# A change to a kernel

A Trainium2 kernel in raw Bass. Each change is traced through the code before it is run; then its result is given, and at the end why.

## The inputs

From the reference program:

~~~python
D_MODEL = 1024
BATCH = 1
SEQ = 512
DEPTH = 1
CTX_LEN = 256
GRID_W = 64
NORM_EPS = 1e-6
RW_HEAD = 64
RW_HEADS = D_MODEL // RW_HEAD
RW_DIM = RW_HEADS * RW_HEAD
RW_DECAY_LORA = 64
RW_AAA_LORA = 64
RW_GATE_LORA = 128
RW_GN_EPS = 64e-5
RW_COLS = 3 * RW_DIM + 2 * RW_DECAY_LORA + 2 * RW_AAA_LORA + RW_GATE_LORA
RW_SPLITS = (RW_DIM, 2 * RW_DIM, 3 * RW_DIM, 3 * RW_DIM + 2 * RW_DECAY_LORA, 3 * RW_DIM + 2 * RW_DECAY_LORA + 2 * RW_AAA_LORA)
SSM_DIM = 2 * D_MODEL
SSM_HEAD = 64
SSM_HEADS = SSM_DIM // SSM_HEAD
SSM_GROUPS = 4
SSM_HPG = SSM_HEADS // SSM_GROUPS
SSM_STATE = 128
SSM_CONV = 5
SSM_CHUNK = 128
SSM_BC = SSM_GROUPS * SSM_STATE
SSM_CONV_DIM = SSM_DIM + 2 * SSM_BC
SSM_COLS = SSM_DIM + SSM_CONV_DIM + 2 * SSM_HEADS
GATE_COLS = 2 * D_MODEL
N_IN = RW_COLS + SSM_COLS + GATE_COLS
IN_SPLITS = (RW_COLS, RW_COLS + SSM_COLS)
N_EXPERTS = 16
EXPERT_FF = 1024
EC_CAPACITY = 2
F32 = jnp.float32
RET_HEADS = 4
RET_DK = 128
GDN_HEADS = 4
GDN_DK = 128
def setup_inputs(seed=0):
    out = dict(first_inputs(seed))
    for name, value in second_inputs(seed + 1).items():
        if name != "x":
            out[name + "_2"] = value
    return out
def setup_inputs(seed=0):
    import zlib
    import numpy as np
    out = dict(_drawn_inputs(seed))
    spreads = {}
    factors = {'norm2_post': 7.26,
     'rw_w2': 2.853,
     'rw_a0': 2.948,
     'rw_ln_w': 5.894,
     'rw_ln_b': 4.918,
     'ssm_conv_b': 2.711,
     'ssm_d': 4.277,
     'ssm_norm': 3.924,
     'mod_b_2': 3.171,
     'norm_mix_w_2': 6.648,
     'gdn_a_log_2': 3.306,
     'gdn_norm_w_2': 8.0,
     'norm_ffn_w_2': 4.952,
     'b_group_2': 7.866,
     'b_router_2': 27.464}
    for name, (base, spread) in spreads.items():
        noise = np.random.default_rng([zlib.crc32(name.encode()), seed]).standard_normal(out[name].shape)
        drawn = base * np.exp(spread * noise) if base else spread * noise
        out[name] = jnp.asarray(drawn.astype(out[name].dtype))
    for name, factor in factors.items():
        out[name] = (out[name] * factor).astype(out[name].dtype)
    return out
~~~

## The kernel

This version passes the check below. Parts that the changes do not touch are left out, as marked.

~~~python
from contextlib import ExitStack, contextmanager
import numpy as np
import concourse.bass as bass
from concourse import mybir
F32 = mybir.dt.float32
U32 = mybir.dt.uint32
ALU = mybir.AluOpType
ACT = mybir.ActivationFunctionType
AX = mybir.AxisListType
P = 128
D = 1024
KC = D // P
SEQ, CTX = 512, 256
NT = CTX + SEQ
# ... lines 15 to 19 left out
RW_NCH = NT // RW_C
RW_CC = CTX // RW_C
# ... lines 22 to 49 left out
def constants():
    i = np.arange(P)
    row, col = i[:, None], i[None, :]
    same = row // RW_C == col // RW_C
# ... lines 54 to 62 left out
    parts["chunk_start"] = np.broadcast_to((np.arange(NT) % RW_C != 0) * 1.0, (P, NT))
# ... lines 64 to 68 left out
    at, where = 0, {}
# ... lines 70 to 73 left out
def level_masks():
    i = np.arange(P)
    row, col = i[:, None], i[None, :]
# ... lines 77 to 82 left out
    where = {name: (P * n, P * n + P) for n, name in enumerate(parts)}
# ... lines 84 to 90 left out
def shift(dve, link, ps, bank, dst, mu0, mu1, rest, with_ctx):
    streams = [(dst[:, CTX:NT], ps[:, bank, :], SEQ)] if with_ctx else [(dst, ps[:, bank, :], SEQ)]
    if with_ctx:
        streams.append((dst[:, 0:CTX], ps[:, bank + 1, 0:CTX], CTX))
# ... lines 95 to 98 left out
def opening(nc, consts, cs, a, hT, xw, xa, xg, ahead):
    NTT, NB, NM = NT // P, 4, 2
    cst = lambda name: consts[:, WHERE[name][0]:WHERE[name][1]]
    tile = lambda t: slice(P * t, P * t + P)
    halves = lambda k: ((slice(CTX, NT), 0), (slice(0, CTX), 1))
    with ExitStack() as keep:
# ... lines 105 to 107 left out
        bias, g = sb("op_bias", [P, 2 * KC]), sb("op_g", [P, KC])
# ... lines 109 to 112 left out
        mus, rest, pre = sb("op_mu", [P, 3, 2]), sb("op_rest", [P, 3]), sb("op_pre", [P, 2, NT])
        ps = keep.enter_context(nc.psum_tensor("op_ps", [P, 8, 512], F32, allow_name_mangling=True))
        tbank = lambda t, h: 2 * (t % 2) + h
        with stage(nc) as (s, block, _):
# ... lines 117 to 119 left out
            def _(sp):
                sp.dma_start(craw[:, :, :], a["cvec"]).then_inc(s.c_in, 16)
                sp.dma_start(consts[:, :], a["consts"]).then_inc(s.consts_in, 16)
                for j in range(NB):
                    if j == NB - 1:
                        sp.dma_start(bias[:, :], a["ada_cols"]).then_inc(s.cols_in, 16)
                        sp.dma_start(g[:, :], a["norm1_pre"]).then_inc(s.cols_in, 16)
                    sp.dma_start(modw[:, j, :, :], a["ada"][j]).then_inc(slab_in[j], 16)
                    for t in range(2 * j, min(2 * j + 2, NTT)):
                        src = a["ctx"][tile(t), :] if t < CTX // P else a["x"][tile(t - CTX // P), :]
                        sp.dma_start(x[:, t, :], src).then_inc(x_in[t], 16)
# ... lines 131 to 135 left out
            def _(pe):
# ... lines 137 to 157 left out
                def lora(b):
# ... lines 159 to 165 left out
                    for k in range(KC):
                        if b == 0:
                            pe.wait_ge((s.scaled_by_dve, s.scaled_by_act)[k % 2], k // 2 + 1)
                        pe.matmul(ps[:, bank, :], w[:, k, tile(b)], hT[:, k, CTX:NT], start=k == 0, stop=k == KC - 1)
                    for k in range(KC):
                        mm = pe.matmul(ps[:, bank + 1, 0:CTX], w[:, k, tile(b)], hT[:, k, 0:CTX], start=k == 0, stop=k == KC - 1)
# ... lines 172 to 184 left out
            def _(act):
# ... lines 186 to 208 left out
                for k in range(1, KC, 2):
# ... lines 210 to 213 left out
                    for cols, m in halves(k):
                        ins = act.activation(hT[:, k, cols], hT[:, k, cols], ACT.Identity, bias=mods[:, k, m:m + 1], scale=a1[:, k, m:m + 1])
                    ins.then_inc(s.scaled_by_act, 1)
                act.wait_ge(s.shifted, 1)
                act.activation(xw, pre[:, 0, :], ACT.Tanh).then_inc(s.activated, 1)
                act.wait_ge(s.shifted, 3)
                act.activation(xg, pre[:, 1, :], ACT.Sigmoid)
            @block.vector
            def _(dve):
# ... lines 223 to 257 left out
                link(dve.tensor_tensor(mods[:, :, :], ps[:, 4, 0:2 * KC * NM].rearrange("p (k m) -> p k m", m=NM), free_copies(bias[:, :], NM), ALU.add))
# ... lines 259 to 269 left out
                for b in range(3):
# ... lines 271 to 273 left out
                    dst = xa if b == 1 else pre[:, b // 2, :]
                    shift(dve, link, ps, 2 * (b % 2), dst, mus[:, b, 0:1], mus[:, b, 1:2], rest[:, b:b + 1], True)
                    dve.sem_inc(s.shifted, 1)
def rwkv(nc, cst, hT, xw, xa, xg, w, slabs, lora, pars, ya_dram, mods):
# ... lines 278 to 280 left out
    MU, W0, A0, KK, KA, RK, LNW, LNB = 0, 6, 8, 10, 11, 12, 13, 14
# ... lines 282 to 285 left out
    rows = lambda h: slice(64 * h, 64 * h + 64)
# ... lines 287 to 293 left out
    with ExitStack() as keep:
        sb = lambda name, shape: keep.enter_context(nc.sbuf_tensor(name, shape, F32))
        lws = sb("rw_lw", [P, 2, 2, P])
# ... lines 297 to 300 left out
        kc, vc, rc = sb("rw_k", [P, NT]), sb("rw_v", [P, NT]), sb("rw_r", [P, SEQ])
        kk, qq, ee, e1 = (sb(f"rw_{n}", [P, NT]) for n in ("kk", "q", "e", "e1"))
        sgs, aas = sb("rw_sg", [P, 2, NT]), sb("rw_a", [P, 2, NT])
# ... lines 304 to 320 left out
        t1 = tk[:, 12:16, :, 192:256].rearrange("p u h n -> p (u h) n")
        t2 = tk[:, 0:4, :, 192:256].rearrange("p u h n -> p (u h) n")
        cond = sb("rw_cond", [P, KC, 32])
        mw = sb("rw_mod_w", [P, SLOTS, 4 * MW])
        mrow = sb("rw_mod_row", [P, MW])
        ps = keep.enter_context(nc.psum_tensor("rw_ps", [P, 8, 512], F32))
# ... lines 327 to 333 stand in the diff
        product_bank = lambda q: 4 if q else NEAR[0]
        halved = lambda a: a.rearrange("p (d u) n -> p d u n", d=2)
        mod_stores = [(0, 0, 2, 0, 320, 0), (1, 0, 2, 0, 192, 320), (1, 2, 3, 192, 320, 512), (2, 2, 3, 0, 320, 640), (3, 2, 3, 0, 320, 960)]
        NMOD = 16 * len(mod_stores)
        def mod_parts(c):
            for g, r0, r1, lo, hi, at in mod_stores:
                m, first = (mod_a, (c + 4) * 512 + at) if at < 512 else (mod_b, c * 768 + at - 512)
                yield mrow[32 * g + r0:32 * g + r1, lo:hi], m[1][:, first:first + hi - lo].broadcast_to([r1 - r0, hi - lo]), m[2][0:r1 - r0, first:first + hi - lo]
        with stage(nc) as (s, block, _):
# ... lines 343 to 347 left out
            def _(sp):
                def next_pair(p):
# ... lines 350 to 352 left out
                    sp.dma_start(lws[:, p % 2, :, :], lora[p, :, 0:2, :]).then_inc(lora_in[p % 2], 16)
# ... lines 354 to 361 left out
                def mod_bias(c):
# ... lines 363 to 366 left out
                    for row, bias, _ in mod_parts(c):
                        sp.dma_start(row, bias).then_inc(s.mod_bias, 16)
# ... lines 369 to 406 left out
                    pool.memset(xb[:, :, :].rearrange("p i c -> p (i c)")[:, 0:1024:33], -1.0).then_inc(s.xb_set, 1)
            @block.tensor
            def _(pe):
                where = {(1, 0): ps[:, 0, :], (1, 1): ps[:, 3, 0:256], (2, 0): ps[:, 1, :], (2, 1): ps[:, 3, 256:512], (0, 0): ps[:, 2, :]}
                def project_part(j, part, k0, k1):
                    for k in range(k0, k1):
                        tokens = hT[:, k, CTX:NT] if part == 0 else hT[:, k, 0:CTX]
# ... lines 414 to 424 stand in the diff
                        mm = pe.matmul(ps[:, 0, 2 * t:2 * t + 2], e1[:, P * t:P * t + P], halves[:, 0:P:64], start=True, stop=True)
                    mm.then_inc(s.kk_summed, 1)
                def kk_spread(p):
                    pe.wait_ge(s.norm_wide, p + 1)
                    for t in range(6):
                        out = ps[:, 3, P * t:P * t + P] if t < 2 else ps[:, 0, P * (t - 2):P * (t - 2) + P]
                        mm = pe.transpose(out, kk[:, P * t:P * t + P], ident)
# ... lines 432 to 440 left out
                def near(c, d):
                    pe.wait_ge(s.filled, 2 * c + d + 1)
                    left, right = (kr, bk) if d else (bk, kr)
                    for u in range(RW_NCH * d, RW_NCH * d + RW_NCH):
                        for h in range(2):
                            mm = pe.matmul(ps[rows(h), NEAR[u // 8], cols(u % 8)], left[rows(h), u, 0:64], right[rows(h), u, 0:64], start=True, stop=True)
                        if u % 8 == 7:
                            mm.then_inc(s.near_done, 1)
                def turn_y(c):
                    pe.wait_ge(s.normed, c + 1)
                    for x in range(8):
                        for h in range(2):
                            r = rows(h)
                            mm = pe.matmul(ps[r, YT, cols(x)], t1[r, x, :], ident[r, r], start=True, stop=True)
                    mm.then_inc(s.y_turned, 1)
                def turn_v(c):
                    if c:
                        pe.wait_ge(state_ready[0], 10 * c)
                    for x in range(RW_NCH):
                        for h in range(2):
                            mm = pe.matmul(ps[rows(h), 6 + x // 8, cols(x % 8)], vc[rows(h), cols(x)], fold[rows(h), :], start=True, stop=True)
                    mm.then_inc(s.v_turned, 1)
                def keys(c, q):
# ... lines 464 to 470 left out
                    for x in range(4):
                        for h in range(2):
                            u = 4 * q + x
                            mm = pe.matmul(ps[rows(h), product_bank(q), P * x:P * x + n], bk[rows(h), u, 64:P], kr[rows(h), u, 0:n], start=True, stop=True)
                    mm.then_inc(s.products, 1)
                    if not is_ctx(q):
                        for x in range(4):
                            for h in range(2):
                                u = 4 * q + x
                                mm = pe.matmul(ps[rows(h), 5, cols(x)], bk[rows(h), u, 0:64], kr[rows(h), u, 64:P], start=True, stop=True)
# ... lines 481 to 485 left out
                    for side in range(2):
                        for x in range(4):
                            for h in range(2):
                                pe.matmul(ps[rows(h), 6, cols(2 * x + side)], bk[rows(h), 4 * q + x, cols(side)], fold[rows(h), :], start=True, stop=True)
                    for x in range(4):
                        for h in range(2):
                            mm = pe.matmul(ps[rows(h), 7, cols(4 * (q % 2) + x)], kr[rows(h), 4 * q + x, 0:64], fold[rows(h), :], start=True, stop=True)
                    mm.then_inc(s.tokens, 1)
                def value_part(c):
                    pe.wait_ge(s.masked, 10 * c + 10)
                    pe.wait_ge(s.tokens_kept, 6 * c + 6)
                    for g in range(3):
                        for u in range(8 * g, 8 * g + 8):
                            for h in range(2):
                                mm = pe.matmul(ps[rows(h), 4 + g, cols(u % 8)], tk[rows(h), u, 1, 0:64], tk[rows(h), u, 1, 64:P], start=True, stop=True)
# ... lines 501 to 522 left out
                def wu(c, q):
                    if q >= 2:
                        pe.wait_ge(s.wu_kept, 6 * c + q - 1)
                    for x in range(4):
                        for h in range(2):
                            u = 4 * q + x
                            mm = pe.matmul(ps[rows(h), 4 + q % 2, P * x:P * x + P], xt[rows(h), u, :], kx[rows(h), u, :], start=True, stop=True)
                    mm.then_inc(s.wu_done, 1)
                def mr(c, q):
# ... lines 532 to 535 left out
                    for x in range(4):
                        u = 4 * q + x
                        for h in range(2):
                            mm = pe.matmul(ps[rows(h), 6 + q % 2, P * x:P * x + n], tk[rows(h), u, 0, 0:64], tk[rows(h), u, 0, P:P + n], start=True, stop=True)
                    mm.then_inc(s.mr_done, 1)
                def new_part(c):
                    for g in range(3):
                        if g == 2:
                            pe.wait_ge(s.mr_kept, 6 * c + 5)
                        for u in range(8 * g, 8 * g + 8):
                            for side in range(2):
                                for h in range(2):
                                    mm = pe.matmul(ps[rows(h), 4 + g, cols(u % 8)], tk[rows(h), u, side, P:192], tk[rows(h), u, side, 64:P], start=side == 0, stop=side == 1)
                        mm.then_inc(s.n_done, 1)
                def scan_step(c, step):
                    for d in range(2):
# ... lines 552 to 554 left out
                        if step + 1 < RW_NCH:
                            for h in range(2):
                                mm = pe.matmul(ps[rows(h), SCAN[d], 0:64], tk[rows(h), u, 0, 0:64], state(d, step)[rows(h), :], start=True, stop=True)
                            mm.then_inc(scan_done[d], 1)
                        if step <= 8:
                            v = RW_NCH * d + step - 1 + RW_CC
                            for side in range(2):
                                for h in range(2):
                                    pe.matmul(ps[rows(h), Y, cols(step - 1)], tk[rows(h), v, side, 192:256], tk[rows(h), v, side, 64:P],
                                              start=step == 1 and d == 0 and side == 0, stop=False, skip_group_check=True)
                        if step >= RW_CC:
                            end = step == RW_NCH - 1 and d == 1
                            for h in range(2):
                                mm = pe.matmul(ps[rows(h), Y, cols(order[d][step] - RW_CC)], tk[rows(h), u, 1, 0:64], state(d, step)[rows(h), :],
# ... lines 569 to 571 left out
                for c in range(-1, PAIRS):
# ... lines 573 to 584 left out
                    if prep:
# ... lines 586 to 594 left out
                        lora_products(p, 0)
                    if core:
                        keys(c, 1)
                    if prep:
                        project_part(1, 0, 3, 6)
                        pe.wait_ge(s.gates, 4 * p + 2)
                        lora_products(p, 1)
                    if core:
                        keys(c, 2)
                    if prep:
                        project_part(1, 0, 6, 8)
                        pe.wait_ge(s.gates, 4 * p + 4)
# ... lines 607 to 655 left out
                    if core:
# ... lines 657 to 659 left out
                        pe.matmul(ps[:, GATE, :], gw[:, :], xg[:, CTX:NT], start=True, stop=True).then_inc(s.gate_done, 1)
                    if prep:
                        pe.wait_ge(s.kk_done, p + 1)
                    for step in range(1, RW_NCH):
                        if core:
                            scan_step(c, step)
                        if prep and step <= 4:
                            project_part(2, 1, 2 * step - 2, 2 * step)
                turn_y(LAST)
# ... lines 669 to 680 stand in the diff
                def factors(p, d):
                    act.wait_ge(s.exponents, 2 * p + d + 1)
                    if d == 0:
                        act.wait_ge(s.kk_summed, p + 1)
                        act.activation(e1[:, :], qq[:, :], ACT.Exp, scale=-KAPPA).then_inc(s.first_exp, 1)
                    else:
                        act.activation(e1[:, :], ee[:, :], ACT.Exp, scale=KAPPA).then_inc(s.first_exp, 1)
# ... lines 688 to 710 left out
                for c in range(-1, PAIRS):
                    core, p = c >= 0, c + 1
                    prep = p < PAIRS
                    par = pars2[:, p % 2, :]
                    if core:
# ... lines 716 to 718 left out
                        turned = chunks(ps[:, 6:8, :].rearrange("p b n -> p (b n)")[:, 0:NT])
# ... lines 720 to 728 left out
                    if prep:
                        act.wait_ge(par_in[p % 2], 16 * (p // 2) + 16)
                        act.wait_ge(s.rest_ready, p + 1)
                        gates(p, 0)
                    if core:
                        keep_tokens(c, 1)
                    if prep:
                        gates(p, 1)
# ... lines 737 to 739 left out
                    if prep:
                        centre(p, 1, 0, kc[:, CTX:NT], ps[:, 0, :])
                        centre(p, 1, 1, kc[:, 0:CTX], ps[:, 3, 0:256])
# ... lines 743 to 757 left out
                    if prep:
                        act.wait_ge(s.shifted_k, p + 1)
                        act.activation(e1[:, :], kc[:, :], ACT.Square, scale=par[:, KK:KK + 1]).then_inc(s.kk_squared, 1)
# ... lines 761 to 784 left out
                    if prep:
                        factors(p, 1)
                        act.activation(half[:, :, :], half[:, :, :], ACT.Exp, scale=-KAPPA).then_inc(s.halved, 1)
                        centre(p, 2, 0, vc[:, CTX:NT], ps[:, 1, :])
                        centre(p, 2, 1, vc[:, 0:CTX], ps[:, 3, 256:512])
                deviation(LAST)
            @block.vector
            def _(dve):
# ... lines 793 to 820 left out
                            mask(c, j // 5)
                    dve.transpose(by_row[:, :, :].rearrange("p u c -> p c u"), xb[:, :, :].rearrange("p i c -> p c i")).then_inc(s.turned, 1)
                    dve.transpose(by_col[:, :, :].rearrange("p u i -> p i u"), xb[:, :, :]).then_inc(s.turned, 1)
                def neighbours(p, j, part, dst, u, n):
                    dve.wait_ge(s.named(f"centred{j}{part}"), p + 1)
                    par = pars2[:, p % 2, :]
# ... lines 827 to 833 stand in the diff
                    link(dve.tensor_scalar(half[:, d, :], q3[:, :, RW_C - 1], 0.5, None, ALU.mult))
                    link(dve.tensor_tensor(q3, q3, free_copies(half[:, d, :], RW_C), ALU.subtract))
# ... lines 836 to 842 stand in the diff
                    link(dve.scalar_tensor_tensor(aa, aa, 1.0, kc[:, :], ALU.add, ALU.mult))
                    if d == 0:
                        dve.tensor_copy(ksum[:, :], aa[:, CTX:NT]).then_inc(s.ksum_started, 1)
                    else:
                        dve.wait_ge(s.ksum_started, p + 1)
                        link(dve.tensor_tensor(ksum[:, :], ksum[:, :], aa[:, CTX:NT], ALU.add))
                def fill(p, d):
# ... lines 850 to 854 left out
                    dve.tensor_tensor(bk[:, u, 0:64], token_cut(sgs[:, d, :]), token_cut(bf[:, :]), ALU.mult)
                    dve.tensor_tensor(bk[:, u, 64:P], token_cut(aas[:, d, :]), token_cut(bf[:, :]), ALU.mult)
# ... lines 857 to 870 left out
                for c in range(-1, PAIRS):
                    core, p = c >= 0, c + 1
                    prep = p < PAIRS
                    par = pars2[:, p % 2, :]
                    if prep:
                        dve.wait_ge(par_in[p % 2], 16 * (p // 2) + 16)
                        link(dve.tensor_tensor(rest[:, :], par[:, 0:6:2], par[:, 1:6:2], ALU.add))
                        dve.tensor_scalar(rest[:, :], rest[:, :], -1.0, 1.0, ALU.mult, ALU.add).then_inc(s.rest_ready, 1)
                    if core:
                        dve.wait_ge(s.bonus_done, c + 1)
                        dve.tensor_tensor(t2, chunks(ps[:, 3, :]), chunks(vc[:, CTX:NT]), ALU.mult).then_inc(s.bonus_kept, 1)
                        substitute(c)
                    if prep:
                        neighbours(p, 1, 0, kc[:, CTX:NT], ps[:, 0, :], SEQ)
                        neighbours(p, 1, 1, kc[:, 0:CTX], ps[:, 3, 0:256], CTX)
# ... lines 886 to 902 left out
                    if prep:
# ... lines 904 to 906 left out
                        dve.scalar_tensor_tensor(kk[:, CTX:NT], kc[:, CTX:NT], par[:, KK:KK + 1], ps[:, 0, :], ALU.mult, ALU.mult)
                        dve.scalar_tensor_tensor(kk[:, 0:CTX], kc[:, 0:CTX], par[:, KK:KK + 1], ps[:, 3, 0:256], ALU.mult, ALU.mult).then_inc(s.kk_done, 1)
# ... lines 909 to 933 left out
                    if prep:
                        neighbours(p, 2, 0, vc[:, CTX:NT], ps[:, 1, :], SEQ)
# ... lines 936 to 938 left out
                    if prep:
                        neighbours(p, 2, 1, vc[:, 0:CTX], ps[:, 3, 256:512], CTX)
# ... lines 941 to 957 left out
                    if prep:
# ... lines 959 to 965 left out
                        dve.scalar_tensor_tensor(ksum[:, :], ksum[:, :], par[:, RK:RK + 1], rc[:, :], ALU.mult, ALU.mult).then_inc(s.prepared, 1)
# ... lines 967 to 979 left out
SSM_H, SSM_G, SSM_C = 32, 4, 128
HPG = SSM_H // SSM_G
NCH = NT // SSM_C
CCH = CTX // SSM_C
GW = HPG * 64
# ... lines 985 to 1004 left out
def ssm_branch(nc, cst, hT, hTp, dt_slab, dt_bias, a_log, tok, ssq, blocks, z_slabs, pars, dcoef, gains, yb_dram, cum_dram, w, wz, gate_slabs):
# ... lines 1006 to 1008 left out
    A, B, T, ST, YI, IN = (0, 1), 2, 3, (4, 5), 6, 7
# ... lines 1010 to 1013 left out
    with ExitStack() as keep:
        sb = lambda name, shape: keep.enter_context(nc.sbuf_tensor(name, shape, F32))
        par = sb("sg_par", [P, SSM_G, 36])
        dco = sb("sg_dco", [P, SSM_G * HPG])
        gain = sb("sg_gain", [P, SSM_G, 4])
        acc = sb("sg_acc", [P, 2, NT])
        xc = sb("sg_xc", [P, 2, NT])
# ... lines 1021 to 1026 left out
        xw = sb("sg_xw", [P, 2, GW])
# ... lines 1028 to 1035 left out
        ps = keep.enter_context(nc.psum_tensor("sg_ps", [P, 8, 512], F32))
        DT, CUM, ACROSS = 4, (5, 6), (7, 4)
        wdt = zs[:, 0, :].rearrange("p (k n) -> p k n", k=KC)
        bias, alog = zs[:, 1, 0:64], zs[:, 1, 64:128]
# ... lines 1040 to 1043 left out
        with stage(nc) as (s, block, _):
# ... lines 1045 to 1049 left out
            def _(sp):
# ... lines 1051 to 1066 left out
                sp.dma_start(bias, dt_bias.broadcast_to([P, 64])).then_inc(s.rows_in, 16)
# ... lines 1068 to 1070 left out
                sp.dma_start(par[:, :, :], pars.rearrange("g p b n -> p g (b n)")).then_inc(s.par_in, 16)
# ... lines 1072 to 1104 left out
            def _(pool):
                for k in range(KC):
                    rows = hT[:, k, CTX:NT].rearrange("p (r w) -> p w r", w=64)
                    pool.tensor_copy(hTp[:, k, :].rearrange("p (w r) -> p w r", w=64), rows).then_inc(s.permuted, 1)
                pool.memset(ssq[:, :], 0.0).then_inc(s.ssq_zero, 1)
            @block.tensor
            def _(pe):
# ... lines 1112 to 1137 left out
                def context(p, j):
# ... lines 1139 to 1141 left out
                    for k in range(KC):
                        mm = pe.matmul(ps[:, B, 0:CTX], w[:, j, k, :], hT[:, k, 0:CTX], start=k == 0, stop=k == KC - 1)
                    mm.then_inc(s.ctx_done, 1)
                def turn(p, j, part):
                    at = 11 * p
                    if j == 1:
                        pe.wait_ge(s.silu, 6 * p + 2)
                        pe.wait_ge(s.turn_kept, 10 * p + 2)
                        for c in range(nl):
                            mm = pe.matmul(ps[:, T, P * c:P * c + P], bt[:, CTX + P * c:CTX + P * c + P], ct[:, p % 2, P * c:P * c + P], start=True, stop=True)
                        mm.then_inc(s.turned, 1)
                        return
                    src = bt if j == 0 else xc[:, j % 2, :]
# ... lines 1155 to 1160 left out
                    for i, c in enumerate(range(CCH, NCH) if part == 0 else range(CCH)):
                        mm = pe.transpose(ps[:, T, P * i:P * i + P], src[:, P * c:P * c + P], cst("ident"))
# ... lines 1163 to 1173 left out
                def recur(c, n):
# ... lines 1175 to 1185 left out
                    if step + 1 < NCH:
# ... lines 1187 to 1189 left out
                        pe.matmul(ps[:, ST[d], :], btok[:, c % 2, ch, :], xw[:, n % 2, :], start=True, stop=True).then_inc(st_done[d], 1)
# ... lines 1191 to 1240 left out
            def _(act):
                def decay(m):
                    g, (c, d, q) = m // 16, item(m % 16)
                    act.wait_ge(cum_in[m % RING], 16 * (m // RING) + 16)
                    for h in range(4):
                        here = kern[:, m % RING, P * h:P * h + P]
                        own = rates(g, 2, d, c + CCH)[:, 4 * q + h:4 * q + h + 1]
                        act.activation(here, here, ACT.Relu, bias=own, scale=-1.0).then_inc(s.clamped, 1)
                    act.wait_ge(s.clamped, 4 * m + 4)
                    act.activation(kern[:, m % RING, :], kern[:, m % RING, :], ACT.Exp, scale=-1.0).then_inc(s.decayed, 1)
                def silu(p, j):
                    b = ORDER[j]
                    act.wait_ge(s.convolved, 6 * p + j + 1)
                    bias = par[:, p, 6 * b + 5:6 * b + 6]
# ... lines 1255 to 1262 left out
                    if b == 5:
                        act.activation(ct[:, p % 2, :], acc[:, j % 2, CTX:NT], ACT.Silu, bias=bias).then_inc(s.silu, 1)
                    else:
                        dst = bt if b == 4 else xc[:, j % 2, :]
                        act.activation(dst, acc[:, j % 2, :], ACT.Silu, bias=bias).then_inc(s.silu, 1)
                def keep_turn(p, j, part):
# ... lines 1269 to 1271 left out
                    src = ps[:, T, 0:P * count].rearrange("p (c n) -> p c n", n=P)
                    if j == 0:
                        act.copy(btok[:, p % 2, chunks, :], src).then_inc(s.turn_kept, 1)
                    else:
                        act.copy(x[:, p % 2, chunks, P * (j - 2):P * (j - 2) + P], src).then_inc(s.turn_kept, 1)
# ... lines 1277 to 1282 left out
                def keep_rows(c, chunk):
# ... lines 1284 to 1290 left out
                    for b in range(4):
                        dst = ybt[:, b, :].rearrange("p (r w) -> p w r", w=64)[:, 16 * chunk:16 * chunk + 16, :]
                        src = ps[:, bank, P * b:P * b + P].rearrange("p (w r) -> p w r", r=8)
                        ins = act.activation(dst, src, ACT.Copy, scale=gain[:, c, b:b + 1])
# ... lines 1295 to 1335 left out
            def _(dve):
                link = linker(dve, s.dve_link)
                def taps(p, j, out, src, n):
                    b = ORDER[j]
                    tap = lambda i: par[:, p, 6 * b + i:6 * b + i + 1]
                    link(dve.tensor_scalar(out, src, tap(2), None, ALU.mult))
                    for i in (0, 1, 3, 4):
                        lo, hi = max(0, 2 - i), min(n, n + 2 - i)
                        link(dve.scalar_tensor_tensor(out[:, lo:hi], src[:, lo + i - 2:hi + i - 2], tap(i), out[:, lo:hi], ALU.mult, ALU.add))
                def conv_latent(p, j):
# ... lines 1346 to 1349 left out
                    taps(p, j, acc[:, j % 2, CTX:NT], ps[:, A[j % 2], :], SEQ)
# ... lines 1351 to 1353 left out
                def conv_context(p, j):
                    dve.wait_ge(s.ctx_done, 5 * p + j - (j > 1) + 1)
                    taps(p, j, acc[:, j % 2, 0:CTX], ps[:, B, 0:CTX], CTX)
# ... lines 1357 to 1364 left out
                def weigh_state(c, n):
                    step, d = n // 2, n % 2
                    ch = steps[d][step]
                    dve.tensor_tensor(by_head(xw[:, n % 2, :]), by_head(x[:, c % 2, ch, :]), free_copies(rates(c, 5, d, ch), 64), ALU.mult).then_inc(s.xw_ready, 1)
# ... lines 1369 to 1403 left out
                def step_sizes():
                    dve.wait_ge(s.rows_in, 32)
                    dve.wait_ge(s.dt_product, 2)
                    link(dve.tensor_tensor(dt_x, ps[:, DT, 0:64 * NCH].rearrange("p (c h) -> p c h", h=64), per_unit(bias, NCH), ALU.add))
# ... lines 1408 to 1476 left out
def merge(nc, hT, ya_dram, yb_dram, ssq, ssq_dram, gates, proj_a, proj_b, m, ga, gb):
    NTT = SEQ // P
    with ExitStack() as keep:
# ... lines 1480 to 1483 left out
        ps = keep.enter_context(nc.psum_tensor("mg_ps", [P, 8, 512], F32))
        with stage(nc) as (s, block, _):
# ... lines 1486 to 1488 left out
            def _(sp):
# ... lines 1490 to 1495 left out
                rows = ssq_dram.rearrange("(w t r) -> r w t", t=4, r=2)
                for r in range(2):
                    sp.dma_start(rstd[64 * r:64 * r + 64, :], rows[r], allow_slow_non_contiguous=True).then_inc(s.ssq_in, 16)
                for j, (dst, src) in enumerate(((ga, gates[1]), (gb[:, :, :], gates[3]), (pa[:, :, :], proj_a[1]), (pb[:, :, :], proj_b[1]))):
                    sp.wait_ge(done[j], NTT)
                    sp.dma_start(dst, src).then_inc(landed[j], 16)
            @block.tensor
            def _(pe):
                def product(n, j):
                    half, t = n // NTT, n % NTT
                    w, src, nk, off = ((ga, hT, KC, CTX), (gb, hT, KC, CTX), (pa, yaT, KC, 0), (pb, ybT, 2 * KC, 0))[j]
# ... lines 1507 to 1515 left out
                    for k in range(nk):
                        mm = pe.matmul(ps[:, 4 * (n % 2) + j, :], src[:, k, off + P * t:off + P * t + P], w[:, k, :], start=k == 0, stop=k == nk - 1)
# ... lines 1518 to 1525 left out
            def _(act):
                act.wait_ge(s.mean, 1)
                act.activation(rstd[:, :], rstd[:, :], ACT.Sqrt).then_inc(s.root, 1)
                for n in range(2 * NTT):
                    if n >= 2:
                        act.wait_ge(s.merged, n - 1)
                    for j in range(2):
                        act.wait_ge(done[j], n + 1)
                        act.activation(gate[:, n % 2, j, :], ps[:, 4 * (n % 2) + j, :], ACT.Sigmoid).then_inc(s.gates, 1)
            @block.vector
            def _(dve):
# ... lines 1537 to 1541 left out
                for n in range(2 * NTT):
# ... lines 1543 to 1545 left out
                    dve.wait_ge(s.gates, 2 * n + 2)
# ... lines 1547 to 1551 left out
def settle(nc, cst, source, rows, norm, x_in, x_out, cols, head, lg, xT=None, xn_dram=None, xn_keep=None, ahead=()):
    NTT, H, KB = SEQ // P, 2, 8
    STEPS = ((0, 0), (1, 0), (0, 1), (1, 1), (2, 0), (2, 1), (3, 0), (3, 1))
    step_of = {th: n for n, th in enumerate(STEPS)}
    m, slabs, left, right = source
    gate_row, norm_row = rows
# ... lines 1558 to 1560 left out
    with ExitStack() as keep:
        sb = lambda name, shape: keep.enter_context(nc.sbuf_tensor(name, shape, F32, allow_name_mangling=True))
        if m is not None:
            mT, w = sb("se_mT", [P, KB, SEQ]), sb("se_w", [P, H, KB, 512])
            left, right = mT, lambda k, h: w[:, h, k, :]
# ... lines 1566 to 1568 left out
        gate, row = sb("se_gate", [P, D]), sb("se_row", [P, D])
# ... lines 1570 to 1574 left out
        ps = keep.enter_context(nc.psum_tensor("se_ps", [P, 8, 512], F32, allow_name_mangling=True))
# ... lines 1576 to 1578 left out
        with stage(nc) as (s, block, _):
            w_in, xn_stored = [s.w_in0, s.w_in1], [s.xn_stored0, s.xn_stored1]
            @block.sync
            def _(sp):
# ... lines 1583 to 1594 left out
                for dst, src, landed in ahead:
                    sp.dma_start(dst, src).then_inc(landed, 16)
# ... lines 1597 to 1607 left out
            def _(pe):
                def product(n, ks):
# ... lines 1610 to 1616 left out
                    for k in ks:
                        mm = pe.matmul(ps[:, ybank(t, h), :], left[:, k, tile(t)], right(k, h), start=k == 0, stop=k == KB - 1)
# ... lines 1619 to 1663 left out
            def _(act):
# ... lines 1665 to 1684 left out
                def keep_xT(t):
                    act.wait_ge(s.turned, H * t + 1)
                    for k in range(4):
                        ins = act.activation(xT[:, k, tile(t)], ps[:, 4, tile(k)], ACT.Identity, bias=sh[:, k:k + 1], scale=a[:, k:k + 1])
# ... lines 1689 to 1715 left out
            def _(dve):
                link = linker(dve, s.dve_link)
                def mean(dst, ss, t, squared, done):
                    for h in range(H):
                        dve.wait_ge(squared, done[h])
                        if h == 0:
                            link(dve.tensor_scalar(dst[:, t:t + 1], ss[:, t, 0:1], 1.0 / D, EPS, ALU.mult, ALU.add))
                    return dve.scalar_tensor_tensor(dst[:, t:t + 1], ss[:, t, 1:2], 1.0 / D, dst[:, t:t + 1], ALU.mult, ALU.add)
# ... lines 1724 to 1803 left out
def choice_experts(nc, cst, lg, positions, idx, scat, xn_dram, a_col, sh_col, ring, spare, early, w_slabs, ye):
# ... lines 1805 to 1809 left out
    with ExitStack() as keep:
# ... lines 1811 to 1813 left out
        at = sb("ct_at", [NE, CAP], U32)
# ... lines 1815 to 1822 left out
        ps = keep.enter_context(nc.psum_tensor("ex_ps", [P, 8, 512], F32, allow_name_mangling=True))
        with stage(nc, early.all) as (s, block, _):
# ... lines 1825 to 1839 left out
            def _(sp):
# ... lines 1841 to 1846 left out
                for g in range(FIRST, TOTAL):
                    dst, landed, _ = home(g)
                    for half in range(2):
                        ks = slice(4 * half, 4 * half + 4)
                        sp.wait_ge(s.used, part_used(before(g), half))
                        sp.dma_start(dst[:, ks, :], w_slabs[g][:, ks, :]).then_inc(landed, 16)
# ... lines 1853 to 1860 left out
            def _(pe):
# ... lines 1862 to 1866 left out
                def both_experts(g, src, bank):
# ... lines 1868 to 1870 left out
                    for k in range(KC):
                        for j in range(2):
                            mm = pe.matmul(ps[halves[j], bank, :], src[:, k, halves[j]], home(g + j)[0][:, k, :], start=k == 0, stop=k == KC - 1)
# ... lines 1874 to 1962 left out
HEADS = 4
# ... lines 1964 to 1967 left out
def gdn_decays(nc, cst, lg, dt_bias, a_log, tok, w_ahead, first_slabs, tables):
    H = HEADS
    with ExitStack() as keep:
        sb = lambda name, shape: keep.enter_context(nc.sbuf_tensor(name, shape, F32, allow_name_mangling=True))
        bias = sb("gd_bias", [P, H])
        alog = sb("gd_alog", [P, H])
        x, u, v, z = (sb(n, [P, CH2, H]) for n in ("gd_x", "gd_u", "gd_v", "gd_z"))
        ps = keep.enter_context(nc.psum_tensor("gd_ps", [P, 2, 512], F32, allow_name_mangling=True))
        with stage(nc) as (s, block, _):
            @block.sync
            def _(sp):
                sp.dma_start(bias[:, :], dt_bias.broadcast_to([P, H])).then_inc(s.rows_in, 16)
# ... lines 1980 to 1982 left out
                for table, src in tables:
                    sp.dma_start(table, src).then_inc(s.tables_in, 16)
# ... lines 1985 to 1987 left out
            def _(pe):
                pe.wait_ge(s.scaled, 1)
                for n, a in enumerate((0, 7)):
# ... lines 1991 to 1995 left out
            def _(act):
                act.activation(tok[:, 5, :, :], lg[:, :, H:2 * H], ACT.Sigmoid)
# ... lines 1998 to 2003 left out
            def _(dve):
                link = linker(dve, s.dve_link)
                dve.wait_ge(s.rows_in, 32)
                link(dve.tensor_tensor(x[:, :, :], lg[:, :, 0:H], per_unit(bias[:, :], CH2), ALU.add))
# ... lines 2008 to 2026 left out
def mixer_heads(nc, cst, xmT, tok, slabs, taps, decay, rope, norm_w, m, w, blank):
# ... lines 2028 to 2030 left out
    at = lambda h, a, c: tok[:, a, c, h:h + 1]
    per_chunk = lambda a: a.rearrange("p (c i) -> p c i", i=P)
    units = lambda a: a[:, 0:2 * P].rearrange("p (u i) -> p u i", i=P)
    TURN_BANK = (0, 1, 2, 3, 0)
    PAIR_BANK = (3, 0)
    with ExitStack() as keep:
        sb = lambda name, shape: keep.enter_context(nc.sbuf_tensor(name, shape, F32))
        par = sb("mh_par", [P, HEADS, 16])
# ... lines 2039 to 2057 left out
        nothing = sb("mh_nothing", [P, D])
        ps = keep.enter_context(nc.psum_tensor("mh_ps", [P, 8, 512], F32))
        with stage(nc) as (s, block, _):
# ... lines 2061 to 2064 left out
            def _(sp):
                sp.dma_start(par[:, :, :], taps.rearrange("h p b n -> p h (b n)")).then_inc(s.par_in, 16)
# ... lines 2067 to 2085 left out
            def _(pe):
# ... lines 2087 to 2121 left out
                def turn(h, n):
# ... lines 2123 to 2128 left out
                    for c in range(CH2):
                        src = (kn, kb, qn)[n][:, c, :] if n < 3 else qkr[:, c, P * (n - 3):P * (n - 3) + P]
                        mm = pe.transpose(ps[:, TURN_BANK[n], P * c:P * c + P], src, ident)
# ... lines 2132 to 2233 left out
            def _(act):
# ... lines 2235 to 2252 left out
                def gates(h, n):
                    t, dst = n % 4, (gate_r, gate_g)[n // 4 - 1]
                    i = 8 * h + n - 4
                    act.wait_ge(s.token_major, 12 * h + n + 1)
                    act.activation(dst[:, t, :], ps[:, 4 + t, 0:256], ACT.Silu)
                    if i >= 2:
                        act.wait_ge(s.gated, i - 1)
                    act.activation(sg[:, n % 2, :], ps[:, 4 + t, 256:512], ACT.Sigmoid).then_inc(s.token_kept, 1)
                def keep_turn(h, n):
                    dst = (turned[:, 0, :], kq[:, :, 0:P], kq[:, :, P:2 * P], turned[:, 1, :], turned[:, 2, :])[n]
                    act.wait_ge(s.turns, 5 * h + n + 1)
                    src = ps[:, TURN_BANK[n], :]
                    act.copy(dst, per_chunk(src) if n in (1, 2) else src).then_inc(s.turns_kept, 1)
# ... lines 2266 to 2284 left out
                for h in range(HEADS):
# ... lines 2286 to 2294 left out
                    gates(h, 4)
                    keep_turn(h, 3)
                    keep_turn(h, 4)
                    gates(h, 5)
                    act.wait_ge(s.diff_ready, h + 1)
                    act.activation(dm[:, :, :], dm[:, :, :], ACT.Exp).then_inc(s.decay_ready, 1)
                    for n in range(6, 10):
                        gates(h, n)
                    retain_square(h, 0)
                    retain_square(h, 1)
                    gates(h, 10)
# ... lines 2306 to 2309 left out
                    gates(h, 11)
# ... lines 2311 to 2328 left out
            def _(dve):
# ... lines 2330 to 2332 left out
                def tap(h, b, i):
                    one = lambda j: par[:, h, 4 * b + j:4 * b + j + 1]
                    out, src = acc[:, b % 2, :], ps[:, 5 + b % 2, :]
                    if i == 0:
# ... lines 2337 to 2339 left out
                        link(dve.tensor_scalar(out, src, one(3), None, ALU.mult))
                    else:
                        d = 4 - i
                        link(dve.scalar_tensor_tensor(out[:, d:SEQ], src[:, 0:SEQ - d], one(i - 1), out[:, d:SEQ], ALU.mult, ALU.add))
# ... lines 2344 to 2363 left out
                def gate(h, n):
                    t, dst = n % 4, (gate_r, gate_g)[n // 4 - 1]
                    dve.wait_ge(s.token_kept, 12 * h + n + 1)
                    dve.tensor_tensor(dst[:, t, :], dst[:, t, :], sg[:, n % 2, :], ALU.mult).then_inc(s.gated, 1)
# ... lines 2368 to 2497 left out
def route(nc, cst, raw, bias, weight, slot, npass, ahead):
    NTT, G, E = SEQ // P, 4, 4
    MORE = -(-SEQ // SLOTS) - 1
    with ExitStack() as keep:
# ... lines 2502 to 2514 left out
        ps = keep.enter_context(nc.psum_tensor("rt_ps", [P, 2, 512], F32, allow_name_mangling=True))
        with stage(nc) as (s, block, _):
            @block.sync
            def _(sp):
                for dst, src in ahead:
                    sp.dma_start(dst, src).then_inc(s.ahead_in, 16)
# ... lines 2521 to 2534 left out
            def _(dve):
                link = linker(dve, s.dve_link)
                link(dve.tensor_tensor(lg[:, :, :], raw, per_unit(bias, NTT), ALU.add))
# ... lines 2538 to 2573 left out
                for j, h in enumerate((h1, h2)):
                    for dst, a in ((weight[:, :, j], comb[:, :, :]), (slot[:, 0, :, j], counts), (slot[:, 1, :, j], per_unit(cst("base"), NTT))):
                        link(dve.tensor_tensor(pick[:, :, :], flat(h), a, ALU.mult))
                        link(dve.tensor_reduce(dst, pick[:, :, :], AX.X, ALU.add))
# ... lines 2578 to 2583 left out
def grouped_experts(nc, cst, slot, weight, npass, cols, xn, drams, w_slabs, ring, gates, x, ss):
# ... lines 2585 to 2587 left out
    gate, gate_q = gates
    ident = cst("ident")
    tile = lambda t: slice(P * t, P * t + P)
    both = [slice(64 * b, 64 * b + 64) for b in range(2)]
# ... lines 2592 to 2595 left out
    U, UQ, T, XT, Y = (0, 1), (2, 7), 3, 4, 6
    turns_before = lambda i, q: i + q
    count = nc.values_load(npass[0:1, 0:1], min_val=1, max_val=6)
    with ExitStack() as keep:
# ... lines 2600 to 2602 left out
        row, low, high = (sb(n, [P, NTT, 2]) for n in ("ge_row", "ge_low", "ge_high"))
# ... lines 2604 to 2609 left out
        ps = keep.enter_context(nc.psum_tensor("ge_ps", [P, 8, 512], F32, allow_name_mangling=True))
        with nc.Fori(0, count):
            with stage(nc) as (s, block, _):
# ... lines 2613 to 2767 left out
                def _(dve):
                    link = linker(dve, s.dve_link)
                    def keep_turned(dst):
                        for k in range(KC):
                            ins = dve.tensor_scalar(dst[:, k, :], ps[:, XT + k // 4, tile(k % 4)], a[:, k:k + 1], sh[:, k:k + 1], ALU.mult, ALU.add)
# ... lines 2773 to 2829 left out
def lay_out(i):
# ... lines 2831 to 2871 left out
    out["gates"] = halves(w[:, RW_COLS + 5184:])
# ... lines 2873 to 2894 left out
    RQ, RK, RV, RG, GQ, GK, GV, GZ, GA, SA, SB = 0, 512, 1024, 2048, 3072, 3584, 4096, 5120, 6144, 6152, 7176
# ... lines 2896 to 2922 left out
def program(nc, a, out):
    with ExitStack() as keep:
# ... lines 2925 to 2940 left out
        with ExitStack() as mixer:
            hT = mixer.enter_context(nc.sbuf_tensor("hT", [P, KC, NT], F32, allow_name_mangling=True))
            with ExitStack() as rw:
              xw, xa, xg = (rw.enter_context(nc.sbuf_tensor(n, [P, NT], F32)) for n in ("xw", "xa", "xg"))
              w = rw.enter_context(nc.sbuf_tensor("rw_w", [P, KC, 3 * P], F32))
              opening(nc, consts, cs[:, :, :], a, hT, xw[:, :], xa[:, :], xg[:, :], (w, a["rw_slabs"][0]))
              rwkv(nc, cst, hT, xw, xa, xg, w, a["rw_slabs"], a["rw_lora"], a["rw_pars"], ya_dram,
                   (cs, (a["ada"], a["ada_b"], mod1), (a["mod2_w"], a["mod2_b"], mod2)))
            w, wz = (mixer.enter_context(nc.sbuf_tensor(n, shape, F32)) for n, shape in (("sg_w", [P, 6, KC, P]), ("sg_wz", [P, KC, GW])))
            with ExitStack() as ssm:
# ... lines 2951 to 2953 left out
                ssm_branch(nc, cst, hT, hTp, a["dt_slab"], a["dt_bias"], a["a_log"], tok, ssq, a["xbc_blocks"], a["z_slabs"], a["conv_pars"],
                           a["ssm_d"], a["ssm_gain"], yb_dram, cum_dram, w, wz, a["gates"])
# ... lines 2956 to 3021 left out
~~~

## The check

Each version is built for the chip and then run in the instruction-level simulator with its race detector on. The run must end, and the outputs must be finite and agree with the reference within bounds. A version can fail by a data race, a semaphore race, a deadlock, NaN or inf, wrong values, a read of memory that it has not written, or a refusal by the build. The simulator fills memory that was never written with NaN and refuses most reads of bytes that still belong to an earlier tile.

## Change 1, to the kernel above

~~~diff
--- before.py
+++ after.py
@@ -327,7 +327,7 @@
         facs = fac[:, :, :].rearrange("p d c -> p (d c)")
         state = lambda d, step: kx[:, unit(d, 0), 0:64] if step == 1 else kx[:, unit(d, step), 64:P]
         token_cut = lambda a, lo=0: a.rearrange("p (c t) -> p c t", t=RW_C)[:, lo:, :]
-        XW, XA, XC = 1, 2, 3
+        XS, XC = (1, 2), 3
         SCAN, Y, MOD, GATE, YT = (7, 0), 4, 1, 5, 4
         PRODUCTS = (0, 1, 3, 5, 6, 8, 10)
         NEAR = (2, 1, 0)
@@ -414,11 +414,14 @@
                         mm = pe.matmul(where[j, part], w[:, k, P * j:P * j + P], tokens, start=k == 0, stop=k == KC - 1)
                     if k1 == KC:
                         mm.then_inc(s.named(f"projected{j}{part}"), 1)
-                def lora_products(p, d):
-                    for j, src in enumerate((xw, xa)):
-                        pe.matmul(ps[:, (XW, XA)[j], :], lws[rows(d), p % 2, j, :], src[rows(d), CTX:NT], start=True, stop=True)
-                        mm = pe.matmul(ps[:, XC, CTX * j:CTX * j + CTX], lws[rows(d), p % 2, j, :], src[rows(d), 0:CTX], start=True, stop=True)
-                    mm.then_inc(s.lora_done, 1)
+                def lora_products(p, j):
+                    src = (xw, xa)[j]
+                    left = [lws[rows(d), p % 2, j, :] for d in range(2)]
+                    pe.matmul(ps[:, XS[0], :], left[0], src[rows(0), CTX:NT], start=True, stop=True)
+                    pe.matmul(ps[:, XC, CTX:2 * CTX], left[1], src[rows(1), 0:CTX], start=True, stop=True).then_inc(s.lora_half, 1)
+                    pe.matmul(ps[:, XS[1], :], left[1], src[rows(1), CTX:NT], start=True, stop=True)
+                    pe.wait_ge(s.lora_half, 2 * p + j + 1)
+                    pe.matmul(ps[:, XC, 0:CTX], left[0], src[rows(0), 0:CTX], start=True, stop=True).then_inc(s.lora_done, 1)
                 def kk_sums(p):
                     pe.wait_ge(s.kk_squared, p + 1)
                     for t in range(6):
@@ -669,12 +672,13 @@
             @block.scalar
             def _(act):
                 act.wait_ge(s.cleared, 3)
-                def gates(p, d):
-                    act.wait_ge(s.lora_done, 2 * p + d + 1)
+                def gates(p, j):
+                    act.wait_ge(s.lora_done, 2 * p + j + 1)
                     par = pars2[:, p % 2, :]
-                    for j, (dst, bias) in enumerate(((sgs, W0 + d), (aas, A0 + d))):
-                        act.activation(dst[:, d, CTX:NT], ps[:, (XW, XA)[j], :], ACT.Sigmoid, bias=par[:, bias:bias + 1])
-                        act.activation(dst[:, d, 0:CTX], ps[:, XC, CTX * j:CTX * j + CTX], ACT.Sigmoid, bias=par[:, bias:bias + 1]).then_inc(s.gates, 1)
+                    for d in range(2):
+                        dst, bias = (sgs, W0 + d) if j == 0 else (aas, A0 + d)
+                        act.activation(dst[:, d, CTX:NT], ps[:, XS[d], :], ACT.Sigmoid, bias=par[:, bias:bias + 1])
+                        act.activation(dst[:, d, 0:CTX], ps[:, XC, CTX * d:CTX * d + CTX], ACT.Sigmoid, bias=par[:, bias:bias + 1]).then_inc(s.gates, 1)
                 def centre(p, j, part, dst, src):
                     act.wait_ge(s.named(f"projected{j}{part}"), p + 1)
                     act.activation(dst, src, ACT.Copy, scale=rest[:, j:j + 1]).then_inc(s.named(f"centred{j}{part}"), 1)
@@ -827,7 +831,7 @@
                     link(dve.scalar_tensor_tensor(dst[:, 1:n], u[:, 0:n - 1], par[:, 2 * j:2 * j + 1], dst[:, 1:n], ALU.mult, ALU.add))
                     link(dve.scalar_tensor_tensor(dst[:, 0:n - 1], u[:, 1:n], par[:, 2 * j + 1:2 * j + 2], dst[:, 0:n - 1], ALU.mult, ALU.add))
                 def exponents(p, d):
-                    dve.wait_ge(s.gates, 4 * p + 2 * d + 1)
+                    dve.wait_ge(s.gates, 4 * p + d + 1)
                     sg = sgs[:, d, :]
                     link(dve.tensor_tensor_scan(qq[:, :], cst("chunk_start"), sg, 0.0, ALU.mult, ALU.add))
                     q3 = qq[:, :].rearrange("p (c t) -> p c t", t=RW_C)
@@ -836,7 +840,7 @@
                     dve.tensor_tensor(ee[:, :], qq[:, :], sg, ALU.subtract).then_inc(s.exponents, 1)
                 def write_keys(p, d):
                     dve.wait_ge(s.exponents, 2 * p + d + 1)
-                    dve.wait_ge(s.gates, 4 * p + 2 * d + 2)
+                    dve.wait_ge(s.gates, 4 * p + d + 3)
                     sg, aa, ka = sgs[:, d, :], aas[:, d, :], pars2[:, p % 2, KA:KA + 1]
                     link(dve.tensor_tensor(sg, kk[:, :], aa, ALU.mult))
                     link(dve.tensor_scalar(aa, aa, -1.0, ka, ALU.add, ALU.mult))
~~~

### Trace

1. Hunks in order.
   - Constants: `XW, XA, XC = 1, 2, 3` becomes `XS, XC = (1, 2), 3`, the same three PSUM banks.
   - `lora_products`: the second argument becomes j (xw or xa). Both row halves are multiplied per call, and a new semaphore `lora_half` appears.
   - `gates`: indexed by j. One call fills both directions of `sgs` (j=0) or `aas` (j=1), with two increments of `s.gates`.
   - `exponents`: the wait goes from 4p+2d+1 to 4p+d+1.
   - `write_keys`: the wait goes from 4p+2d+2 to 4p+d+3.

2. Do producer and consumer agree on regions? For j=0, bank 1 gets `left[0]` times xw rows 0:64, tokens 256:768 (512 columns, one full bank). Bank 3 columns 256:512 get `left[1]` times rows 64:128, context. Bank 2 gets `left[1]`, latent. Bank 3 columns 0:256 get `left[0]`, context. `gates` reads `XS[d]` for latent and `CTX * d:CTX * d + CTX` for context. For d=0 that is bank 1 and 0:256; for d=1, bank 2 and 256:512. They match. Biases are 6+d for `sgs` and 8+d for `aas`, as before. The weight index j stays 0 for w and 1 for a, and `rows(d)` still selects the direction on both operands. The values are the same.

3. Row tiles. Previously one call stayed in one 64-row group. Now two groups write bank 3, on all 128 partitions. The Trainium skill's PSUM page warns that two TensorE writes from different row tiles into one bank and quadrant collide if concurrent.
   - Matmul 1: row tile 0, bank 1.
   - Matmul 2: row tile 64, bank 3, increments `lora_half`.
   - Matmul 3: row tile 64, bank 2.
   - Matmul 4: row tile 0, bank 3, after `pe.wait_ge(s.lora_half, 2 * p + j + 1)`.

   The only pair sharing a bank is 2 and 4. The increment sits on matmul 2 itself, so it signals completion. Matmul 3 may overlap 4, but in another bank.

4. `lora_half` counts. Calls run (p=0,j=0), (0,1), (1,0) and so on, one increment each, giving 1, 2, 3. The waits are 1, 2, 3, and at p=3,j=1 both are 8. Before each wait exactly that many increments have been issued, all by PE. No later increment can meet an earlier wait, since the next one is issued after it. The wait depends only on an instruction already issued, so it cannot hang. Is the semaphore created? `s` takes arbitrary attribute names across the printed code. The body of `stage` is left out, as is the total number of semaphores.

5. Accumulation bits. Matmuls 2 and 4 both use `start=True, stop=True` in bank 3. The second start clears bits over the bank but not data, and nothing accumulates afterwards on matmul 2's columns. The context result in 256:512 stays intact.

6. Does `lora_done` cover all four matmuls? It is on matmul 4, while matmul 3 is from another row tile and has 512 columns against 256. The tensor-engine page states that matmuls end in program order even across tiles, and that one increment on the last is sound. ACT's reads of banks 1, 2 and 3 are therefore ordered. The count is still one per call, so `act.wait_ge(s.lora_done, 2 * p + j + 1)` matches. The guard of the weight reload is in left-out lines, but after the second call of a pair `lora_done` is 2p+2 and all eight reads are finished, as before.

7. Reuse of the banks inside a pair. Call (p,1) comes after `pe.wait_ge(s.gates, 4 * p + 2)`. `gates(p, 0)` performs two increments, the second after reading bank 2 and XC 256:512. ACT is in order, so banks 1, 2 and 3 are free. After call (p,1), `pe.wait_ge(s.gates, 4 * p + 4)` precedes later use. Between the calls stand `keys(c, 1)` (banks 4 to 7) and `project_part(1, 0, 3, 6)` (bank 0), with no overlap. The waits ahead of call (p,0) lie in left-out lines 586 to 594. The set of banks written by the call, {1,2,3} on all partitions, is unchanged, so whatever frees all three before the call still serves.

8. `s.gates` sequence for p=0: 1 = sgs d0, 2 = sgs d1, 3 = aas d0, 4 = aas d1. `exponents(0,0)` waits 1 and reads sgs d0; `exponents(0,1)` waits 2 and reads sgs d1. `write_keys(0,0)` waits 3 and reads aas d0; `write_keys(0,1)` waits 4 and reads aas d1. For p=5: 21, 22, 23, 24, matching 4p+d+1 and 4p+d+3. The increment rides on the context activation, and the latent one is earlier on the same in-order engine. Any other wait on `s.gates` in left-out lines cannot be judged.

9. Moved write: sgs[:, 1] is now written in `gates(p, 0)`, earlier than before. Who still reads the old pair's copy? `fill(c, 1)` reads `token_cut(sgs[:, d, :])` on DVE, where c = p-1. `substitute(c)` near the top of DVE's iteration needs the near products of both directions, and `near(c, 1)` waits `s.filled` at 2c+2. So `fill(c, 1)` must already have been issued; between the loop top and `substitute` no fill is printed, so it belongs to the previous iteration. ACT waits `act.wait_ge(s.rest_ready, p + 1)` before `gates(p, 0)`. DVE raises it at the top of iteration c, behind every earlier DVE instruction in its FIFO queue. That orders the early overwrite of sgs[:, 1]. A reader on Pool or elsewhere inside left-out lines is not visible.

10. Moved the other way: aas[:, 0] is now written in `gates(p, 1)`, later. Its first printed reader is `write_keys(p, 0)`, guarded by 4p+3. `write_keys` destroys sgs[:, d] with `kk * aa`. Could that precede ACT's write of it? No: 4p+3 or more comes after both sgs writes.

11. Could the stronger wait in `write_keys(p, 0)`, 4p+3 instead of 4p+2, close a cycle? It reads `kk`, whose product is written from banks 0 and 3 after `kk_spread`. Bank 3 holds the k context projection, which cannot be put there until XC is drained, that is after `gates` 4p+4. So the value is already past 4p+3 when `kk` for this pair exists. `exponents(p, 1)` needs 4p+2 instead of 4p+3, a weaker wait. `gates(p, 1)` depends on `lora_products(p, 1)`, which sits where it did behind `keys(c, 1)`.

12. Legality: operands are 64-partition slices at 0 or 64 with 128 weight columns and fp32 outputs within one bank, the shapes used before for each d. `XW` and `XA` have no remaining printed use; left-out lines cannot be checked.

13. Weighing. No printed line yields a fault. The riskiest new access is matmul 4 into bank 3 from row tile 0 after matmul 2 from row tile 64, closed by `pe.wait_ge(s.lora_half, 2 * p + j + 1)`. Next comes the early overwrite of sgs[:, 1], closed by the `rest_ready` wait. The forecast is that it passes, with residual doubt from hidden readers or waits.

Verdict before the run: it passes the check (chance of passing: 84 in 100).

### Result

The version passed the check. It also gave the right result on a Trainium2 chip.

## Why change 1 passed

A near version failed with a data race:

~~~text
PsumBankConflict: PSUM bank conflict (core 0): PE WRITE(rw_ps) and the earlier PE WRITE(rw_ps) both use PSUM bank 3, partitions 0-31, and nothing orders them: the earlier instruction is PE instruction #149 and engine PE is only synchronized with PE instructions through #144. PSUM collision: two Tensor Engine matmuls from different row tiles (stationary operands at SBUF partitions 64 and 0, tiling mode 64x128) write the same PSUM bank quadrant (partitions 0-127 and 0-127) without ordering. The PE array runs different row tiles of one tiling mode concurrently; on trn2 this is NRT error 1004 (PSUM_COLLISION) at 4 or more fp32 columns per matmul and silently wrong sums at 1-2 columns.
[cut]
~~~

From that version to this one:

~~~diff
--- before.py
+++ after.py
@@ -419,6 +419,7 @@
                     left = [lws[rows(d), p % 2, j, :] for d in range(2)]
                     pe.matmul(ps[:, XS[0], :], left[0], src[rows(0), CTX:NT], start=True, stop=True)
-                    pe.matmul(ps[:, XC, CTX:2 * CTX], left[1], src[rows(1), 0:CTX], start=True, stop=True)
+                    pe.matmul(ps[:, XC, CTX:2 * CTX], left[1], src[rows(1), 0:CTX], start=True, stop=True).then_inc(s.lora_half, 1)
                     pe.matmul(ps[:, XS[1], :], left[1], src[rows(1), CTX:NT], start=True, stop=True)
+                    pe.wait_ge(s.lora_half, 2 * p + j + 1)
                     pe.matmul(ps[:, XC, 0:CTX], left[0], src[rows(0), 0:CTX], start=True, stop=True).then_inc(s.lora_done, 1)
                 def kk_sums(p):
~~~

The easiest place to break is PSUM bank 3 inside `lora_products`. Each call now writes it from two row tiles: `left[1]` with `src[rows(1), 0:CTX]` into columns 256:512, then `left[0]` with `src[rows(0), 0:CTX]` into columns 0:256. The columns are disjoint, but both outputs cover all 128 partitions, so bank and quadrants are shared. The removed code used one `rows(d)` per call, so its two bank 3 writes shared a row tile.

What keeps it right is `.then_inc(s.lora_half, 1)` on the first write and `pe.wait_ge(s.lora_half, 2 * p + j + 1)` before the second. Without them the near version reports two PE writes to bank 3, "stationary operands at SBUF partitions 64 and 0". The earlier instruction is #149, with PE synchronized only through #144. The message does not quote the two lines, but bank 3, the 64x128 tiling and the operands at partitions 64 and 0 fit these two matmuls, and the only lines that differ are the increment on the first and the wait before the second.

The rule stands in the PSUM skill page and in the message: different row tiles of one tiling mode may not write one bank quadrant unordered. Queue order alone is not enough. The third matmul may still overlap the fourth, but it writes bank 2. Between the two calls, `pe.wait_ge(s.gates, 4 * p + 2)` orders the next bank 3 write behind ACT's reads. The passing version also ran right on a chip; the near version on a chip is not run.

The trace in hindsight. The forecast was right. Step 3 decided it: it named matmuls 2 and 4 as the only pair of one call sharing a bank and closed them with the `lora_half` wait; the near version's message confirms that risk. Recounted: `lora_half` reaches 8 at p=3, j=1, and `s.gates` gives 21 to 24 at p=5. Step 9 (what `substitute` waits for, where `fill` is called) and step 11 (where the k context projection is issued) rested partly on left-out lines. The pass settles for the checker that `lora_half` exists, that no hidden reader of `sgs` or `aas` races with the moved writes, and that the later `write_keys` wait closes no cycle.

To carry over. When matmuls are regrouped so that one call mixes stationary operands at partitions 0 and 64, list each pair writing the same PSUM bank and quadrant, even at disjoint columns. For a pair of one tiling mode, require between them a wait that proves the earlier matmul complete, such as one on its own completion increment, or an explicit drain.
